# A change to a kernel

A Trainium2 kernel in raw Bass. Each change is traced through the code before it is run; then its result is given, and at the end why.

## The inputs

From the reference program:

~~~python
D_MODEL = 1024
BATCH = 1
SEQ = 1024
DEPTH = 1
CHUNK = 64
RNN_WIDTH = 1024
RNN_HEADS = 8
RNN_HEAD_DIM = RNN_WIDTH // RNN_HEADS
CONV_WIDTH = 4
LRU_C = 8.0
SGU_WIDTH = 1024
SGU_GROUPS = 8
SGU_GROUP_DIM = SGU_WIDTH // SGU_GROUPS
SGU_BLOCK = 2 * CHUNK
D_FF = 3 * D_MODEL
FFN_CONV_WIDTH = 3
N_BRANCHES = 2
N_MOD = 6
EPS = 1e-6
IN_COLS = 2 * RNN_WIDTH + 2 * SGU_WIDTH + N_BRANCHES * D_MODEL
kernel_name = "hybrid_rglru_sgu_convffn_block"
_drawn_inputs = setup_inputs
def setup_inputs(seed: int = 0) -> dict:
    key = jax.random.key(seed)
    ks = jax.random.split(key, 26)
    def nrm(k, shape, scale):
        return jax.random.normal(k, shape, jnp.float32) * scale
    a_c = jax.random.uniform(ks[12], (DEPTH, RNN_WIDTH), jnp.float32, 0.9, 0.999)
    s = a_c ** (1.0 / LRU_C)
    lru_lambda = jnp.log(s) - jnp.log1p(-s)
    return {
        "x": nrm(ks[0], (BATCH, SEQ, D_MODEL), 1.0),
        "c": nrm(ks[1], (BATCH, D_MODEL), 1.0),
        "w_ada": nrm(ks[2], (DEPTH, D_MODEL, N_MOD * D_MODEL), D_MODEL ** -0.5),
        "b_ada": nrm(ks[3], (DEPTH, N_MOD * D_MODEL), 0.02),
        "norm_mix_g": 1.0 + nrm(ks[4], (DEPTH, D_MODEL), 0.05),
        "w_in": nrm(ks[5], (DEPTH, D_MODEL, IN_COLS), D_MODEL ** -0.5),
        "rnn_conv_w": nrm(ks[6], (DEPTH, CONV_WIDTH, RNN_WIDTH), CONV_WIDTH ** -0.5),
        "rnn_conv_b": nrm(ks[7], (DEPTH, RNN_WIDTH), 0.02),
        "lru_w_a": nrm(ks[8], (DEPTH, RNN_HEADS, RNN_HEAD_DIM, RNN_HEAD_DIM), RNN_HEAD_DIM ** -0.5),
        "lru_b_a": nrm(ks[9], (DEPTH, RNN_WIDTH), 0.02),
        "lru_w_x": nrm(ks[10], (DEPTH, RNN_HEADS, RNN_HEAD_DIM, RNN_HEAD_DIM), RNN_HEAD_DIM ** -0.5),
        "lru_b_x": nrm(ks[11], (DEPTH, RNN_WIDTH), 0.02),
        "lru_lambda": lru_lambda,
        "sgu_ln_g": 1.0 + nrm(ks[13], (DEPTH, SGU_WIDTH), 0.05),
        "sgu_ln_b": nrm(ks[14], (DEPTH, SGU_WIDTH), 0.02),
        "sgu_w_s": nrm(ks[15], (DEPTH, SGU_GROUPS, SGU_BLOCK, SGU_BLOCK), SGU_BLOCK ** -0.5),
        "sgu_b_s": 1.0 + nrm(ks[16], (DEPTH, SGU_GROUPS, SGU_BLOCK), 0.1),
        "w_branch_a": nrm(ks[17], (DEPTH, RNN_WIDTH, D_MODEL), RNN_WIDTH ** -0.5),
        "w_branch_b": nrm(ks[18], (DEPTH, SGU_WIDTH, D_MODEL), SGU_WIDTH ** -0.5),
        "w_out": nrm(ks[19], (DEPTH, D_MODEL, D_MODEL), D_MODEL ** -0.5),
        "norm_ffn_g": 1.0 + nrm(ks[20], (DEPTH, D_MODEL), 0.05),
        "w_up": nrm(ks[21], (DEPTH, D_MODEL, 2 * D_FF), D_MODEL ** -0.5),
        "ffn_conv_w": nrm(ks[22], (DEPTH, FFN_CONV_WIDTH, 2 * D_FF), FFN_CONV_WIDTH ** -0.5),
        "ffn_conv_b": nrm(ks[23], (DEPTH, 2 * D_FF), 0.02),
        "w_down": nrm(ks[24], (DEPTH, D_FF, D_MODEL), D_FF ** -0.5),
        "norm_final_g": 1.0 + nrm(ks[25], (D_MODEL,), 0.05),
    }
def setup_inputs(seed=0):
    import zlib
    import numpy as np
    out = dict(_drawn_inputs(seed))
    spreads = {}
    factors = {'lru_b_a': 38.301,
     'lru_b_x': 8.0,
     'sgu_ln_g': 6.996,
     'sgu_ln_b': 28.588,
     'ffn_conv_b': 6.072,
     'rnn_conv_b': 3.577,
     'sgu_b_s': 3.564,
     'norm_ffn_g': 2.725}
    for name, (base, spread) in spreads.items():
        noise = np.random.default_rng([zlib.crc32(name.encode()), seed]).standard_normal(out[name].shape)
        drawn = base * np.exp(spread * noise) if base else spread * noise
        out[name] = __import__('jax').numpy.asarray(drawn.astype(out[name].dtype))
    for name, factor in factors.items():
        out[name] = (out[name] * factor).astype(out[name].dtype)
    return out
~~~

## The kernel

This version passes the check below. Parts that the changes do not touch are left out, as marked.

~~~python
from contextlib import ExitStack
import concourse.bass as bass
from concourse import mybir
F32 = mybir.dt.float32
F32R = mybir.dt.float32r
ALU = mybir.AluOpType
ACT = mybir.ActivationFunctionType
AX = mybir.AxisListType.X
P = 128
HALF = 512
EPS = 1e-6
LRU_C = 8.0
def build(nc, a, out):
    _, S, D = a["x"].shape
    KT = D // P
    NB = S // P
# ... lines 17 to 19 left out
    assert S == 2 * HALF and KT == 8 and G == KT and FT % KT == 0 and a["lru_w_a"].shape[2] == P
# ... lines 21 to 31 left out
    for t, rows in enumerate(ROWS):
        at = 0
        for name, n in rows:
# ... lines 35 to 54 left out
    with ExitStack() as ctx:
# ... lines 56 to 59 left out
        TILE = 4 * S
        OFF = {}
        at = BASE
        for name, size in (("H", 8 * 2 * TILE), ("Y", 8 * 2 * TILE), ("X", 8 * TILE),
                           ("WRAW", 2 * TILE), ("WSP", 4 * TILE), ("T", 4 * TILE), ("BD", 3 * KB),
# ... lines 65 to 68 left out
        def place(name, shape, dt, region, offset=0):
            return nc.alloc_sbuf_tensor_at(name, [P] + shape, dt, offset=OFF[region] + offset)
        QUAD = 8 * HALF * 4
        KH = KT // 2
        HALF_OP = KH * P * 4
        def quad(name, region, offset):
            return place(name, [2, KH, HALF], F32R, region, offset)
        yq = place("yq", [4, 2, KH, HALF], F32R, "Y")
        b11, b21, b22, b12 = (yq[:, i, :, :, :] for i in range(4))
        t1q, t2q, t3q = (quad(n, "H", i * QUAD) for i, n in enumerate(("t1q", "t2q", "t3q")))
        t4q = quad("t4q", "Y", 3 * QUAD)
        t1w, t2w, t3w = (place(n, [KH, HALF], F32, "H", i * QUAD + QUAD // 2) for i, n in enumerate(("t1w", "t2w", "t3w")))
        raw = [place(f"raw{i}", [KH, P], F32, r, o) for i, (r, o) in enumerate(
            [("WRAW", i * HALF_OP) for i in range(4)] + [("T", 0), ("T", HALF_OP)])]
        wop = [place(f"wop{i}", [2, KH, P], F32R, "WSP", 2 * i * HALF_OP) for i in range(4)]
        snap_p1 = place("snap_p1", [HALF], F32, "T", 3 * TILE)
        snap_p5 = place("snap_p5", [HALF], F32, "T", 3 * TILE + 4 * HALF)
        snap_u2 = place("snap_u2", [HALF], F32, "BD")
        snap_u2r = place("snap_u2r", [HALF], F32, "T", 2 * TILE)
        xtok = place("xtok", [NB, D], F32, "Y")
        ada_w = [place(f"ada_w{i}", [KT, HALF], F32, r, o * QUAD) for i, (r, o) in enumerate(
            [("H", 0), ("Y", 3), ("H", 1), ("Y", 2)])]
        x0T = place("x0T", [KT, S], F32, "H", 2 * QUAD)
        tn = place("tn", [KT, S], F32, "X")
        sq0 = place("sq0", [S], F32, "T", 1 * TILE)
        prow = place("prow", [4, P], F32, "T", 2 * TILE)
        diag0 = place("diag0", [NB, P], F32, "T", 3 * TILE)
        mod_row = place("mod_row", [HALF], F32, "T", 2 * TILE + 4 * HALF)
        rbc0 = place("rbc0", [S], F32, "T", 1 * TILE)
        part_acc = [place(f"part_acc{i}", [HALF], F32, r, o + i % 2 * 4 * HALF) for i, (r, o) in enumerate(
            [("WSP", 3 * TILE), ("WSP", 3 * TILE), ("T", 3 * TILE), ("T", 3 * TILE)])]
        xc_split = place("xc_split", [2, S], F32R, "X")
        xc = [place(f"xc{i}", [S], F32, "X", (3 - i) * TILE) for i in range(2)]
        gg = [place(f"gg{i}", [S], F32, "X", (4 + i) * TILE) for i in range(2)]
        th, m2 = (place(n, [S], F32, "X", (6 + i) * TILE) for i, n in enumerate(("th", "m2")))
        la_a = place("la_a", [S], F32, "H", 3 * QUAD)
        ti = [place(f"ti{i}", [S], F32, "H", 3 * QUAD + (1 + i) * TILE) for i in range(2)]
        bd_raw = place("bd_raw", [2, P], F32, "BD")
        bd_split = place("bd_split", [2, 2, P], F32R, "BD", 2 * P * 4)
        vv = place("vv", [KT, S], F32, "X")
        tg = [place(f"tg{i}", [S], F32, "T", (1 + i) * TILE) for i in range(2)]
        ws_raw = place("ws_raw", [G, P], F32, "T", 1 * TILE)
        vstage = place("vstage", [G, P], F32, "H", 3 * QUAD)
        sbias = place("sbias", [G, P], F32, "H", 3 * QUAD + TILE)
        vhat = place("vhat", [G, P], F32, "H", 3 * QUAD + 2 * TILE)
        wsT = place("wsT", [G, P], F32, "H", 3 * QUAD + 3 * TILE)
        ya_split = place("ya_split", [KT, 2, S], F32R, "H")
        ya_raw = [place("ya_raw0", [KH, S], F32, "H", 3 * QUAD), place("ya_raw1", [KH, S], F32, "Y")]
        yb_split = [place(f"yb_split{k}", [2, S], F32R, "Y", ((1 + k // 2) % 4) * QUAD + k % 2 * 2 * TILE) for k in range(KT)]
        merged_split = place("merged_split", [KT, 2, S], F32R, "H")
        xT = place("xT", [KT, S], F32, "X")
# ... lines 120 to 127 stand in the diff
        n22, n12 = (place(n, [KH, HALF], F32, "H", (i + 1) * QUAD) for i, n in enumerate(("n22", "n12")))
        HID_AT = [("H", 3 * QUAD), ("H", 3 * QUAD + QUAD // 2), ("T", TILE), ("H", 0)]
        hid = [place(f"hid{i}", [2, S], F32R, r, o) for i, (r, o) in enumerate(HID_AT)]
        hidw = [place(f"hidw{i}", [2, S], F32, r, o) for i, (r, o) in enumerate(HID_AT)]
        part_b = [place(f"part_b{i}", [2, HALF], F32R, r, o) for i, (r, o) in enumerate(HID_AT)]
        part_t = [place(f"part_t{i}", [2, HALF], F32R, r, o) for i, (r, o) in enumerate(HID_AT)]
        raw_t = [place(f"raw_t{i}", [2, HALF], F32, r, o) for i, (r, o) in enumerate(HID_AT)]
        part_3 = [place(f"part_3{i}", [2, HALF], F32R, r, o + TILE) for i, (r, o) in enumerate(HID_AT)]
        DK = 2
        D_SIZE = 2 * DK * HALF * 4
# ... lines 138 to 140 left out
        dq = [place(f"dq{i}", [2, DK, HALF], F32, r, o * D_SIZE) for i, (r, o) in enumerate(D_AT)]
        q = place("q", [S], F32, "T", 3 * TILE)
        sq = place("sq", [S], F32, "Y", 3 * QUAD)
        diag = place("diag", [NB, P], F32, "Y", 3 * QUAD + TILE)
        n11_rows, n21 = place("n11_rows", [KH, S], F32, "H", 3 * QUAD), place("n21", [KH, HALF], F32, "T", TILE)
        n11 = n11_rows[:, :, 0:HALF]
        qf = place("qf", [S], F32, "H", QUAD)
        sqf = [place(f"sqf{i}", [HALF], F32, "H", QUAD + TILE + i * 4 * HALF) for i in range(4)]
        fin = place("fin", [KT, S], F32, "Y")
        otok = place("otok", [NB, D], F32, "Y", 8 * TILE)
# ... lines 151 to 188 left out
        ps = [ctx.enter_context(nc.psum_tensor(f"ps{i}", [P, 2, HALF], F32)) for i in range(4)]
# ... lines 190 to 199 left out
        vch, silu_t, cact_ready, lam_e, lru_consts = (sem(x) for x in ("vector_step", "silu_t", "cact_ready", "lam_e", "lru_consts"))
# ... lines 201 to 203 left out
        u_made, sum_hi, sum_lo = sem("u_made"), sem("sum_hi"), sem("sum_lo")
# ... lines 205 to 212 left out
        tg_ready, tg_spilled, tg_back = sem("tg_ready"), [sem(f"tg_spilled{i}") for i in range(2)], [sem(f"tg_back{i}") for i in range(2)]
# ... lines 214 to 219 left out
        yb_hi, yb_lo, ma_done, mb_done, mg_hi, mg_lo = (
            sem(x) for x in ("yb_hi", "yb_lo", "ma_done", "mb_done", "mg_hi", "mg_lo"))
# ... lines 222 to 229 left out
        dsh_ready, t_made = sem("dsh_ready"), sem("t_made")
# ... lines 231 to 234 left out
        block_landed = [sem(f"block_landed{i}") for i in range(7)]
        tile_done, down_used, fin_ready, sqf_ready, qf_added = (
            sem(x) for x in ("tile_done", "down_used", "fin_ready", "sqf_ready", "qf_added"))
        o_psum, o_act, o_dve, stored = (sem(x) for x in ("o_psum", "o_act", "o_dve", "stored"))
        H = [slice(h * HALF, (h + 1) * HALF) for h in range(2)]
        HB = NB // 2
        SEQ = [("G", 0), ("G", 1)] + [("R", m) for m in range(KT)] + [("ZV", i) for i in range(4)]
        SEQ += [("G", g) for g in range(2, KT)] + [(kind, i) for kind in ("ZU", "A", "B", "O") for i in range(4)]
        NF = len(SEQ)
# ... lines 244 to 249 stand in the diff
        SEQ += [("M", 0)] + [("D", (KT // 2) * c + i) for c in range(len(CHUNKS)) for i in range(KT // 2)] + [("L", 0)]
        PLAIN = 2
        LATE = (PLAIN + 1, PLAIN + 3)
        ND = KT + KT * len(CHUNKS)
        assert CHUNKS[-1][1] == NP
        AT = {item: pos for pos, item in enumerate(SEQ)}
        BANKS = [(ps[2], ps[1]), (ps[0], ps[3])]
        V_BLOCK = {AT["G", 2 + b] if b < 6 else AT["ZU", b - 6]: b for b in range(NB)}
        ADA_AT = {AT["A", 1]: 0, AT["A", 2]: 1, AT["B", 0]: 2, AT["B", 1]: 3}
        SUMS_AT = {AT["A", 2]: 0, AT["A", 3]: 1, AT["B", 1]: 2, AT["B", 3]: 3}
# ... lines 260 to 263 left out
        def left_of(item):
            if item[0] in "ML":
                return [f"D{i}" for i in range(4)]
            if item in (("U", 0), ("B", 3)):
# ... lines 268 to 277 left out
        for item in SEQ:
# ... lines 279 to 292 left out
            for i, name in enumerate(names):
# ... lines 294 to 305 left out
        NB3, N3 = first_op["B", 3], first_op["O", 3]
# ... lines 307 to 309 left out
        HI_ORDER = ("b11", "t1", "t2", "t3", "b21", "t4", "b22")
        LO_ORDER = ("b11", "t1", "t3", "b21", "t2", "t4", "b22")
        BLOCK_ORDER = ("b11", "t1", "t2", "b22", "t3", "b21", "t4")
        PLACE_OF = {"b11": (0, 1), "t1": (0, 2), "b21": (0, 3), "t4": (0, 4), "t2": (1, 1), "b22": (1, 2), "t3": (2, 1)}
        PER_PAIR = (4, 2, 1)
        def hi_made(j, part):
            return part_hi, 7 * j + HI_ORDER.index(part) + 1
        def lo_made(j, part):
            return part_lo, 7 * j + LO_ORDER.index(part) + 1
        def raw_made(j, part):
            return part_raw, 4 * j + ("t1", "t2", "t3", "t4").index(part) + 1
# ... lines 321 to 323 left out
        def prev_unit(pos, kind, back=1):
            return SEQ[pos - back][1] if pos >= back and SEQ[pos - back][0] == kind else None
        def outputs_read(pos, tile):
# ... lines 327 to 331 left out
            if kind in ("ZV", "ZU", "A", "B"):
                return {"ZV": zv_ready, "ZU": zu_ready, "A": ma_done, "B": mb_done}[kind], 2 * u + tile + 1
# ... lines 334 to 340 left out
        def branch_end(kind, t):
            n0 = first_op[kind, t // 2]
            return used_at[n0 + (2 + t % 2 if (kind, t // 2) == ("B", 3) else 2 * (t % 2) + 1)]
        x_keep = nc.dram_tensor("x_keep", (P, KT, S), F32, kind="Internal").ap()
        ya_keep = nc.dram_tensor("ya_keep", (P, KT, S), F32, kind="Internal").ap()
        hid_keep = nc.dram_tensor("hid_keep", (P, 7, 2, FT // 2, HALF), F32, kind="Internal").ap()
        gate_keep = nc.dram_tensor("gate_keep", (P, 2 * KT, S), F32, kind="Internal").ap()
        block = ctx.enter_context(nc.Block())
        @block.sync
        def _(sp):
# ... lines 351 to 358 left out
            def load_modulation(p):
                c0 = (D if p in SCALE_PARTS else 0) + p // 2 * HALF
                for i, k in enumerate((slice(0, KH), slice(KH, KT))):
                    sp.dma_start(ada_w[p][:, k, :], w_ada[:, k, c0:c0 + HALF]).then_inc(ada_landed[p][i], 16)
            def weights(pos, start=0, stop=4):
                kind, u = item = SEQ[pos]
                for name, slot, freed_by in loads[item][start:stop]:
                    if freed_by is not None:
                        sp.wait_ge(f_lo, freed_by + 1)
                    if kind in "ML":
                        i = int(name[1])
                        src = w_down[:, 2 * NP + (2 if kind == "L" else 0) + i % 2, i // 2 * HALF:(i // 2 + 1) * HALF]
# ... lines 371 to 375 left out
                    else:
                        row, half = int(name[1]) - 1, int(name[2]) - 1
                        w, c0 = {"R": (w_in, row * D + u * P), "ZU": (w_in, 2 * D + (2 * u + row) * P),
                                 "ZV": (w_in, 3 * D + (2 * u + row) * P), "G": (w_in, 4 * D + (2 * (u if u > 1 else name[0] == "B") + row) * P),
                                 "A": (w_pa, (u + KH * row) * P), "B": (w_pb, (u + KH * row) * P),
# ... lines 381 to 388 left out
            def spill_gate(g, s):
                sp.wait_ge(tg_ready, 2 * g + s + 1)
                place_of = int((g, s) == (0, 1)) if g < 2 else s
                sp.dma_start(gate_keep[:, 2 * g + s, :], tg[place_of][:, :]).then_inc(tg_spilled[place_of], 16)
            def gate_back(i):
                for s in range(2):
# ... lines 395 to 397 left out
                    else:
                        sp.wait_ge(ma_done if i <= 4 else mb_done, 2 * (i - 1) % KT + s + 1)
                    sp.dma_start(tg[s][:, :], gate_keep[:, KT * (i // KH) + i % KH + KH * s, :]).then_inc(tg_back[s], 16)
            def ada_pieces(e, start, stop):
                ring = ada_ring[e // 2]
                for k in range(start, stop):
# ... lines 404 to 407 left out
                    elif e == 2:
                        sp.wait_ge(*used_at[first_op["B", 0] - 1])
# ... lines 410 to 430 left out
            for pos in range(2, NF):
# ... lines 432 to 473 left out
                if SEQ[now] == ("O", 0):
                    sp.wait_ge(spilled, 16)
                    sp.wait_ge(mg_lo, KT)
                    for i, (ks, part) in enumerate(((slice(0, 2), "t3"), (slice(2, KH), "t3_last"), (slice(KH, KT), "t4_last"))):
                        sp.wait_ge(sum_lo, IN_LO + O_ORDER.index(part) + 1)
                        sp.dma_start(xT[:, ks, :], x_keep[:, ks, :]).then_inc(x_landed[i], 16)
            def part_to_dram(j, part):
# ... lines 481 to 485 left out
                sp.dma_start(hid_keep[:, BLOCK_ORDER.index(part), :, j, :], src[:, :, :].bitcast(F32)).then_inc(part_out[kind], 16)
# ... lines 487 to 537 left out
        def _(pool):
# ... lines 539 to 543 left out
            def weight_sums(item, parts=(0, 1)):
# ... lines 545 to 547 left out
                if 0 in parts:
# ... lines 549 to 552 left out
                    nc.gpsimd.tensor_tensor(s1, a21, a22, ALU.add).then_inc(s_made, 1)
# ... lines 554 to 578 left out
            for i in range(2 * KT - 1):
# ... lines 580 to 584 left out
                else:
                    pool.wait_ge(qf_added, i)
                    nc.gpsimd.tensor_tensor(qf[:, H[h]], qf[:, H[h]], sqf[i % 4][:, :], ALU.add).then_inc(qf_added, 1)
        @block.tensor
        def _(pe):
# ... lines 590 to 739 left out
            def plain_unit(banks, n0, right, free, k_sem=None):
                for s, psum in enumerate(banks):
# ... lines 742 to 757 left out
            FIRST = BANKS[0] + BANKS[1]
# ... lines 759 to 796 left out
            def between(pos, w):
                past = BANKS[(pos - 1) % 2]
# ... lines 799 to 830 left out
            for pos in range(2, AT["A", 0]):
                unit(pos, 0 if pos == 2 else None, between)
            def branch_free(pos):
                def free(s):
                    set_free(pos, s)
                    if s == 1 and pos in SUMS_AT:
# ... lines 837 to 839 left out
                        column_sums(ada_acc[e // 2], KT, BANKS[(pos - 1) % 2][0][:, 0, 0:KT]).then_inc(ada_psum, 1)
# ... lines 841 to 847 left out
            for i in range(4):
                pos = AT["A", i]
                plain_unit(BANKS[pos % 2], first_op["A", i], branch_a, branch_free(pos), ya_lo if i == 0 else None)
            for i in range(3):
                pos = AT["B", i]
                plain_unit(BANKS[pos % 2], first_op["B", i], branch_b, branch_free(pos), yb_lo if i == 0 else None)
            def last_branch(pos):
                banks, free = BANKS[pos % 2], branch_free(pos)
# ... lines 856 to 873 left out
                        branch_tile(s, k)
            last_branch(AT["B", 3])
            def merged_block(row, column):
                return merged_split[:, row * KH:row * KH + KH, :, H[column]].rearrange("p k x t -> p x k t")
            def part_ready(part):
                return sum_lo, IN_LO + O_ORDER.index(part) + 1
            def proj_unit(pos):
                act_t, val_t = BANKS[pos % 2]
                i, n0, snaps = SEQ[pos][1], first_op[SEQ[pos]], 3 * block_unit[SEQ[pos]]
                rows = [None] * 7
# ... lines 884 to 890 stand in the diff
                set_free(pos, 0)
                product7(act_t[:, 1, :], n0 + 1, to1q, False, rows[1])
                pe.wait_ge(snapped, snaps + 1)
                product7(val_t[:, 0, :], n0 + 2, to2q, True, rows[2])
                pe.wait_ge(snapped, snaps + 2)
                product7(act_t[:, 1, :], n0 + 3, merged_block(1, 1), True, rows[3])
                pe.wait_ge(snapped, snaps + 3)
                product7(val_t[:, 0, :], n0 + 4, to3q, True, rows[4])
                product7(act_t[:, 0, :], n0 + 5, merged_block(1, 0))
                pe.wait_ge(joined, snaps + 2)
                product7(val_t[:, 0, :], n0 + 6, to4q, True, rows[6])
            for i in range(3):
                proj_unit(AT["O", i])
# ... lines 904 to 922 left out
            def first_sums():
                pe.wait_ge(mb_done, KT)
# ... lines 925 to 932 left out
            def second_unit(pos):
                pe.wait_ge(norm_lo, 3 * KT)
                pe.wait_ge(x2_ready, KT)
                plain_unit(BANKS[pos % 2], first_op[SEQ[pos]], normed, lambda s: None)
            def first_unit():
                left = (b11, b21)
                pe.wait_ge(x2_half, 2)
                for k in range(KT):
# ... lines 941 to 945 left out
                    for s, psum in enumerate(BANKS[0]):
# ... lines 947 to 954 left out
                for k, s in turns:
                    if s == 0:
                        pe.wait_ge(norm_lo, 2 * KT + k + 1)
                    done = three(BANKS[0][s][:, 1, :], wop[(NU + 2 * (k // KH) + s) % 4], k % KH, right[k // KH], k % KH,
# ... lines 959 to 961 left out
            LB, OB = BANKS[(len(SEQ) - 1) % 2], BANKS[len(SEQ) % 2]
            OUT_BANK = (OB[0], OB[1], LB[0], OB[0], OB[1], LB[0], LB[1], OB[0])
            quarter = [LB[0][:, 0, :], LB[0][:, 1, :], LB[1][:, 0, :], LB[1][:, 1, :]]
            def middle_down(m, pos):
                n0 = first_op["M", 0]
                bank = BANKS[pos % 2][m % 2]
# ... lines 968 to 1010 left out
            def out_block(i):
# ... lines 1012 to 1018 left out
                elif i > 2:
                    freed = i - OUT_BANK[:i][::-1].index(psum)
# ... lines 1021 to 1045 left out
        def _(act):
            epsc = eps_t[:, 0:1]
            def hi(n):
                slot, landed, count = slot_of[n]
                act.wait_ge(landed, count)
                if n >= 4:
                    act.wait_ge(*used_at[n - 4])
                nc.scalar.activation(wop[n % 4][:, 0, 0:depth[n], :], raw[slot][:, 0:depth[n], :], ACT.Copy).then_inc(f_hi, 1)
            def snap(pos, i):
                act_t, val_t = BANKS[pos % 2]
                base = 3 * block_unit[SEQ[pos]]
                u2 = snap_u2r if pos <= AT["ZV", 0] else snap_u2
                p1, p5 = (snap_o1, snap_o5) if SEQ[pos][0] == "O" else (snap_p1, snap_p5)
# ... lines 1059 to 1065 stand in the diff
                    act.wait_ge(tg_spilled[1], 16)
                nc.scalar.activation(dst[:, :], src, ACT.Copy).then_inc(snapped, 1)
            def param_copy(t):
                n = sum(n for _, n in ROWS[t])
                nc.scalar.activation(pc[:, t * P:t * P + n], ps[0][:, min(t, 1), t * P:t * P + n], ACT.Copy)\
                    .then_inc(param_col, 1)
            for c in range(4):
                act.wait_ge(x_landed[c], 16)
                for i in (2 * c, 2 * c + 1):
                    if i:
# ... lines 1076 to 1102 left out
            def norm_high(k):
                act.wait_ge(tn_ready, k + 1)
                nc.scalar.activation(yq[:, 0:4:3, 0, k, :] if k < KH else yq[:, 1:3, 0, k - KH, :],
                                     tn[:, k, :].rearrange("p (h t) -> p h t", t=HALF), ACT.Identity,
                                     bias=mod[:, k:k + 1]).then_inc(norm_hi, 1)
            u_of = ((t1q, t1w[:, :, :], 1), (t2q, t2w[:, :, :], 2), (t3q, tn[:, 0:KH, H[1]], 4), (t4q, tn[:, KH:KT, H[0]], 3))
            def u_high(i):
# ... lines 1110 to 1116 left out
                if i in (0, 3):
                    nc.scalar.activation(dst[:, 0, :, :], src, ACT.Copy).then_inc(sum_hi, 1)
                else:
                    for k in range(KH):
                        bias = mod[:, KH + k:KH + k + 1] if i == 1 else dsh1[:, k:k + 1]
                        nc.scalar.activation(dst[:, 0, k, :], src[:, k, :], ACT.Identity, bias=bias).then_inc(sum_hi, 1)
# ... lines 1123 to 1142 left out
            def gate_tanh(pos, s):
# ... lines 1144 to 1158 left out
                nc.scalar.activation(tg[place_of][:, :], flat(BANKS[pos % 2][s]), ACT.Tanh, scale=0.5).then_inc(tg_ready, 1)
# ... lines 1160 to 1165 left out
            def conv_start(pos):
# ... lines 1167 to 1172 left out
                nc.scalar.activation(xc[m % 2][:, :], flat(BANKS[pos % 2][0]), ACT.Identity, bias=C("rnn_conv_b", m),
                                     scale=C("rnn_conv_w", (CW - 1) * KT + m)).then_inc(tap0, 1)
            def gate_gelu(pos):
# ... lines 1176 to 1179 left out
                nc.scalar.activation(gg[m % 2][:, :], flat(BANKS[pos % 2][1]), ACT.Gelu_apprx_tanh).then_inc(gelu_done, 1)
# ... lines 1181 to 1220 left out
            def v_gelu(pos, s):
# ... lines 1222 to 1230 left out
                nc.scalar.activation(vv[:, m, :], flat(BANKS[pos % 2][s]), ACT.Gelu_apprx_tanh).then_inc(zv_ready, 1)
# ... lines 1232 to 1240 left out
            def u_gelu(pos, s):
# ... lines 1242 to 1247 left out
                nc.scalar.activation(tg[s][:, :], flat(BANKS[pos % 2][s]), ACT.Gelu_apprx_tanh).then_inc(zu_ready, 1)
# ... lines 1249 to 1271 left out
            for pos in range(2, AT["A", 0]):
# ... lines 1273 to 1276 left out
                for w in range(7):
                    if w in (1, 2, 3):
                        snap(pos, w - 1)
# ... lines 1280 to 1298 left out
                    if w == 3:
# ... lines 1300 to 1306 left out
                        if SEQ[pos] == ("ZV", 1):
                            act.wait_ge(ws_psum, 1)
                            nc.scalar.activation(wsT[:, :, :], blocks(BANKS[(pos - 1) % 2][0]), ACT.Copy).then_inc(ws_ready, 1)
# ... lines 1310 to 1319 left out
                    if m is not None and w == 4:
                        gate_pair(m, BANKS[(pos - 1) % 2])
# ... lines 1322 to 1326 left out
            def merged_high(t):
                act.wait_ge(mb_done, t + 1)
# ... lines 1329 to 1332 left out
                nc.scalar.activation(merged_split[:, row_of(t), 0, :], xT[:, row_of(t), :], ACT.Copy).then_inc(mg_hi, 1)
            for pos in range(AT["A", 0], AT["B", 3]):
                kind, i = SEQ[pos]
                n0 = first_op[kind, i]
                for w in range(4):
# ... lines 1338 to 1345 left out
                    if kind == "B" and i and w == 0:
                        merged_high(2 * i - 2)
                        merged_high(2 * i - 1)
            to_of = {"t1": (to1q[:, :, 0:KH - 1, :], xT[:, 0:KH - 1, H[0]]), "t1_last": (to1q[:, :, KH - 1, :], xT[:, KH - 1, H[0]]),
                     "t2": (to2q[:, :, 0:KH - 1, :], xT[:, KH:KT - 1, H[1]]), "t2_last": (to2q[:, :, KH - 1, :], to2_last[:, :]),
                     "t3": (to3q[:, :, 0:KH - 1, :], xT[:, 0:KH - 1, H[1]]), "t3_last": (to3q[:, :, KH - 1, :], xT[:, KH - 1, H[1]]),
                     "t4": (to4q[:, :, 0:KH - 1, :], xT[:, KH:KT - 1, H[0]]), "t4_last": (to4q[:, :, KH - 1, :], xT[:, KT - 1, H[0]])}
            to_sum = {"t1_last": O_SUMS - 3, "t2_last": O_SUMS - 2, "t3_last": O_SUMS - 1, "t4_last": O_SUMS}
            def to_high(part):
                dst, src = to_of[part]
                act.wait_ge(t_made, to_sum[part] if part in to_sum else O_SUMS - 4)
                if part in ("t1", "t2"):
                    act.wait_ge(*used_at[NB3 + 1])
                if part in ("t3", "t4"):
                    act.wait_ge(*used_at[NB3 + 3])
                nc.scalar.activation(dst[:, 0], src, ACT.Copy).then_inc(sum_hi, 1)
# ... lines 1362 to 1365 left out
            hi(NB3 + 5)
            to_high("t1")
            to_high("t2")
            hi(NB3 + 6)
            merged_high(6)
            to_high("t1_last")
            def proj_square(m):
                act.wait_ge(x2_ready, m + 1)
                if m:
                    act.wait_ge(q2_added, m)
# ... lines 1376 to 1387 stand in the diff
                to_high("t4")
                to_high("t4_last")
                hi(n0 + 6)
            for i in range(3):
                pos = AT["O", i]
                n0 = first_op["O", i]
                if i == 0:
                    first_proj(pos, n0)
                for w in range(4 if i == 0 else 0, 7):
                    if w in (1, 2, 3):
                        snap(pos, w - 1)
# ... lines 1399 to 1404 left out
            def square(m, h, read, added, done):
                act.wait_ge(read, added)
                nc.scalar.activation(sq[:, H[h]], xT[:, m, H[h]], ACT.Square).then_inc(done, 1)
# ... lines 1408 to 1441 left out
            def tap(u, s, pos):
# ... lines 1443 to 1449 left out
                elif u >= 3:
                    act.wait_ge(*part_landed((u - 3) // 2, "b22" if (u - 3) % 2 else "t4" if s else "t3"))
# ... lines 1452 to 1454 left out
                nc.scalar.activation(hidw[slot][:, 1 - s, :], flat(BANKS[pos % 2][s]), ACT.Identity, bias=C("ffn_conv_b", f),
# ... lines 1456 to 1464 left out
            def part_high(j, part):
# ... lines 1466 to 1470 left out
                elif part == "t1":
                    act.wait_ge(*raw_made(j, "t1"))
                    dst, src = part_b[a], raw_t[a][:, 1, :]
                elif part == "t2":
                    act.wait_ge(*raw_made(j, "t2"))
                    dst, src = part_t[b], raw_t[b][:, 1, :]
                elif part == "t3":
                    act.wait_ge(*raw_made(j, "t3"))
                    dst, src = part_3[a], ga[:, H[1]]
                elif part == "b21":
                    act.wait_ge(*part_landed(j, "t1"))
                    dst, src = part_b[a], gb[:, H[0]]
                elif part == "t4":
                    act.wait_ge(*raw_made(j, "t4"))
                    act.wait_ge(*part_landed(j, "b21"))
                    dst, src = part_b[a], gb[:, H[0]]
                else:
                    act.wait_ge(*part_landed(j, "t2"))
                    dst, src = part_t[b], gb[:, H[1]]
                nc.scalar.activation(dst[:, 0, :], src, ACT.Copy).then_inc(part_hi, 1)
            def t_high(i):
# ... lines 1492 to 1497 left out
                nc.scalar.activation(dst[:, 0, :, :], src[:, :, :], ACT.Copy).then_inc(sum_hi, 1)
# ... lines 1499 to 1513 left out
            for pos in range(NF + PLAIN, len(SEQ) - 1):
# ... lines 1515 to 1525 left out
                for w in range(7):
                    if w in (1, 2, 3) and not (w == 2 and (kind, u) == ("U", PLAIN)):
                        snap(pos, w - 1)
                    if kind == "U":
                        if w == 0:
                            tap(u - 1, 1, pos - 1)
                        if w == 1 and u == PLAIN:
                            t_high(3)
                            snap(pos, 1)
                        if w == 1:
                            gelu(u - 1)
                        if u >= 2 * NP + 1:
                            if w == 5:
                                hid_high(u - 1)
                            if u == 2 * NP + 1 and w in (0, 3, 6):
                                part_high(j, {0: "b21", 3: "t4", 6: "b22"}[w])
                        elif u == PLAIN:
                            if w == 2:
                                part_high(j, "t1")
                        elif u % 2:
                            if u == PLAIN + 1 and w == 1:
                                part_high(j, "t3")
# ... lines 1548 to 1551 left out
                            if w == t4_at:
                                part_high(j, "t4")
# ... lines 1554 to 1568 left out
            def finish(i):
# ... lines 1570 to 1573 left out
                nc.scalar.activation(sqf[i % 4][:, :], xT[:, m, H[h]], ACT.Square).then_inc(sqf_ready, 1)
# ... lines 1575 to 1596 left out
        def _(dve):
            V = nc.vector
            steps = [0]
            def step_number(ins):
                steps[0] += 1
                ins.then_inc(vch, 1)
                return steps[0]
            def step(ins):
                dve.wait_ge(vch, step_number(ins))
# ... lines 1606 to 1610 left out
            def join(pos, i):
# ... lines 1612 to 1621 left out
                V.tensor_tensor(out_b, in_b, kept[:, :], ALU.add).then_inc(joined, 1)
# ... lines 1623 to 1657 left out
            def mod_pieces(p, ks):
                acc, mine = part_acc[p], [k for k in range(KT) if k not in PE_ROWS[p]]
                for k in ks:
# ... lines 1661 to 1663 left out
                    else:
                        ins = V.scalar_tensor_tensor(acc[:, :], ada_w[p][:, k, :], cact[:, k:k + 1], acc[:, :], ALU.mult, ALU.add)
# ... lines 1666 to 1691 left out
            def norm_low(k):
                dve.wait_ge(norm_hi, k + 1)
                low = yq[:, 0:4:3, :, k, :] if k < KH else yq[:, 1:3, :, k - KH, :]
                V.scalar_tensor_tensor(low[:, :, 1, :], tn[:, k, :].rearrange("p (h t) -> p h t", t=HALF), mod[:, k:k + 1],
                                       low[:, :, 0, :].bitcast(F32), ALU.add, ALU.subtract).then_inc(norm_lo, 1)
# ... lines 1697 to 1699 left out
            def u_low(i):
                dst, src = u_of[i]
                if i in (0, 3):
                    dve.wait_ge(sum_hi, 1 if i == 0 else 2 + KH)
# ... lines 1704 to 1707 left out
                else:
                    for k in range(KH):
                        bias = mod[:, KH + k:KH + k + 1] if i == 1 else dsh1[:, k:k + 1]
                        dve.wait_ge(sum_hi, (KH + 1) * (i - 1) + k + 2)
# ... lines 1712 to 1784 left out
            def decay_square(m):
                dve.wait_ge(th_ready, m + 1)
                V.scalar_tensor_tensor(m2[:, :], m2[:, :], 1.0, th[:, :], ALU.add, ALU.mult).then_inc(m2_ready, 1)
# ... lines 1788 to 1791 left out
            def scan(m):
                dve.wait_ge(tail_step, m + 1)
                V.tensor_tensor_scan(ti[m % 2][:, :], la_a[:, :], ti[m % 2][:, :], 0.0, ALU.mult, ALU.add).then_inc(scanned, 1)
# ... lines 1795 to 1804 left out
            def mix_out(b, bank):
# ... lines 1806 to 1808 left out
                V.tensor_tensor(vv[:, :, b * P:(b + 1) * P], blocks(bank), sbias[:, :, :], ALU.add).then_inc(mixed_ready, 1)
            def mix_bias(bank):
                dve.wait_ge(r_psum, 1)
                dve.wait_ge(ws_landed, 32)
                for g in range(G):
                    last = V.scalar_tensor_tensor(sbias[:, g, :], blocks(bank)[:, g, :], C("sgu_ln_b", g), sbias[:, g, :],
                                                  ALU.mult, ALU.add)
                last.then_inc(sbias_ready, 1)
            def yb_mul(m):
                dve.wait_ge(mixed_ready, NB)
                dve.wait_ge(zu_ready, m + 1)
                V.tensor_tensor(vv[:, m, :], vv[:, m, :], tg[m % 2][:, :], ALU.mult).then_inc(yb_ready, 1)
# ... lines 1821 to 1828 left out
            for pos in range(2, AT["A", 0]):
# ... lines 1830 to 1833 left out
                past = BANKS[(pos - 1) % 2]
# ... lines 1835 to 1873 left out
            def ada_piece(e, k):
# ... lines 1875 to 1880 left out
                else:
                    dve.wait_ge(ring_used, KT * e + k)
                    V.scalar_tensor_tensor(acc[:, :], w[:, :], cact[:, k:k + 1], acc[:, :], ALU.mult, ALU.add)\
# ... lines 1884 to 1887 left out
            def mod_part(e, bank):
                dve.wait_ge(ada_psum, e + 1)
                V.tensor_tensor(mod[:, (e + 2) * KT:(e + 3) * KT], bank[:, 0, 0:KT], C("b_ada", (e + 2) * KT, KT), ALU.add)\
                 .then_inc(mod_ready, 1)
            def gate_a(t):
                m = row_of(t)
                dve.wait_ge(*branch_end("A", t))
                dve.wait_ge(tg_back[t % 2], 16 * (t // 2 + 1))
                dve.wait_ge(yb_lo, m + 1)
                V.scalar_tensor_tensor(xT[:, m, :], tg[t % 2][:, :], 1.0, flat(BANKS[AT["A", t // 2] % 2][t % 2]),
                                       ALU.add, ALU.mult).then_inc(ma_done, 1)
            def gate_b(t):
                m = row_of(t)
                dve.wait_ge(*branch_end("B", t))
                dve.wait_ge(tg_back[t % 2], 16 * (KT // 2 + t // 2 + 1))
                if t:
                    dve.wait_ge(mb_done, t)
                step(V.scalar_tensor_tensor(mt[:, :], tg[t % 2][:, :], 1.0, flat(BANKS[AT["B", t // 2] % 2][t % 2]),
                                            ALU.add, ALU.mult))
                dve.wait_ge(ma_done, t + 1)
                V.tensor_tensor(xT[:, m, :], xT[:, m, :], mt[:, :], ALU.add).then_inc(mb_done, 1)
            def merged_low(t):
                dve.wait_ge(mg_hi, t + 1)
                V.tensor_tensor(merged_split[:, row_of(t), 1, :], xT[:, row_of(t), :],
                                merged_split[:, row_of(t), 0, :].bitcast(F32), ALU.subtract).then_inc(mg_lo, 1)
            def merged_sum(dst, left, right):
                V.tensor_tensor(dst, left, right, ALU.subtract).then_inc(t_made, 1)
            def pair_sums(k):
                upper, lower = xT[:, k, :], xT[:, KH + k, :]
                dve.wait_ge(mg_lo, 2 * k + 2)
# ... lines 1918 to 1924 left out
            for pos in range(AT["A", 0], AT["B", 3]):
                kind, i = SEQ[pos]
                n0 = first_op[kind, i]
                gate = gate_a if kind == "A" else gate_b
                for w in range(4):
# ... lines 1930 to 1935 left out
                    elif w == 0:
                        (gate_a if SEQ[pos - 1][0] == "A" else gate_b)(2 * SEQ[pos - 1][1] + 1)
                    lo(n0 + w + 3)
                    if kind == "B" and i and w == 2:
# ... lines 1940 to 1943 left out
                    if w == 2 and pos in SUMS_AT:
                        mod_part(SUMS_AT[pos], BANKS[(pos - 1) % 2][0])
# ... lines 1946 to 1950 left out
                    if SEQ[pos] == ("B", 2) and w >= 2:
                        ada_piece(3, 2 * w)
                        ada_piece(3, 2 * w + 1)
                    if w == 2 and not (kind == "B" and i):
                        gate(2 * i)
                    if kind == "B" and i and w == 0:
# ... lines 1957 to 1959 left out
            to_of = {"t1": (to1q[:, :, 0:KH - 1, :], xT[:, 0:KH - 1, H[0]]), "t1_last": (to1q[:, :, KH - 1, :], xT[:, KH - 1, H[0]]),
                     "t2": (to2q[:, :, 0:KH - 1, :], xT[:, KH:KT - 1, H[1]]), "t2_last": (to2q[:, :, KH - 1, :], to2_last[:, :]),
                     "t3": (to3q[:, :, 0:KH - 1, :], xT[:, 0:KH - 1, H[1]]), "t3_last": (to3q[:, :, KH - 1, :], xT[:, KH - 1, H[1]]),
                     "t4": (to4q[:, :, 0:KH - 1, :], xT[:, KH:KT - 1, H[0]]), "t4_last": (to4q[:, :, KH - 1, :], xT[:, KT - 1, H[0]])}
            def proj_sums(i, part):
# ... lines 1965 to 1967 left out
                if part == 0:
# ... lines 1969 to 1971 left out
                    V.tensor_tensor(s1, a21, a22, ALU.add).then_inc(s_made, 1)
                    dve.wait_ge(at["A11"][1], at["A11"][2])
                    dve.wait_ge(s_made, made + 1)
                    V.tensor_tensor(a21, a11, a21, ALU.subtract).then_inc(s_made, 1)
                elif part == 1:
                    dve.wait_ge(f_lo, n0 + 1)
                    dve.wait_ge(s_made, made + 2)
                    V.tensor_tensor(a11, s1, a11, ALU.subtract).then_inc(s_made, 1)
                else:
                    dve.wait_ge(f_lo, n0 + 2)
                    dve.wait_ge(at["A12"][1], at["A12"][2])
                    dve.wait_ge(s_made, made + 3)
# ... lines 1984 to 1990 stand in the diff
            merged_low(4)
            merged_low(5)
            pair_sums(2)
            proj_sums(0, 0)
            lo(NB3 + 4)
            proj_sums(0, 1)
            lo(NB3 + 5)
# ... lines 1998 to 2016 stand in the diff
                part = rs[:, HB * h:HB * h + HB]
                return V.reciprocal(part, part)
            def rms_diag(h):
                dve.wait_ge(ss_root, 1 + h)
                step(inverse_root(h))
                V.tensor_tensor(diag[:, HB * h:HB * h + HB, :], ident[:, :].unsqueeze(1).to_broadcast([P, HB, P]),
                                rs[:, HB * h:HB * h + HB].unsqueeze(2).to_broadcast([P, HB, P]), ALU.mult)\
                 .then_inc(diag_ready, 1)
            def add_square_half(h, squared, n_squared, added, n_added, done):
                dve.wait_ge(squared, n_squared)
                dve.wait_ge(added, n_added)
                V.tensor_tensor(q[:, H[h]], q[:, H[h]], sq[:, H[h]], ALU.add).then_inc(done, 1)
            def add_square(m):
                dve.wait_ge(sq2_ready, m + 1)
                if m == 0:
                    V.tensor_copy(q[:, :], sq_o[:, :]).then_inc(q2_added, 1)
                else:
                    dve.wait_ge(q2_added, m)
                    V.tensor_tensor(q[:, :], q[:, :], sq_o[:, :], ALU.add).then_inc(q2_added, 1)
            def proj_evict(pos, s):
# ... lines 2037 to 2042 left out
                V.scalar_tensor_tensor(xT[:, m, :], flat(BANKS[pos % 2][s]), g1h[:, m:m + 1], xT[:, m, :], ALU.mult, ALU.add)\
                 .then_inc(x2_ready, 1)
            def proj_half(s, h):
# ... lines 2046 to 2050 left out
                V.scalar_tensor_tensor(xT[:, m, H[h]], ps[s][:, h, :], g1h[:, m:m + 1], xT[:, m, H[h]],
                                       ALU.mult, ALU.add).then_inc(x2_ready if h else x2_half, 1)
            def first_proj(pos, n0):
                lo(n0 + 4)
                to_low("t3")
                to_low("t3_last")
                lo(n0 + 5)
                dve.wait_ge(mg_lo, KT)
                dve.wait_ge(t_made, O_SUMS - 2)
                merged_sum(xT[:, KT - 1, H[0]], xT[:, KT - 1, H[0]], to2_last[:, :])
                to_low("t4")
                join(pos, 0)
                join(pos, 1)
                to_low("t4_last")
# ... lines 2065 to 2067 left out
                step(modulation(s2, 4, "norm_ffn_g"))
# ... lines 2069 to 2073 left out
            for i in range(3):
                pos = AT["O", i]
# ... lines 2076 to 2088 left out
            proj_evict(AT["O", 2], 1)
# ... lines 2090 to 2102 left out
            def h2_scaled(n):
# ... lines 2104 to 2106 left out
                V.scalar_tensor_tensor(scaled_of(n), xT[:, k, H[h]], s2[:, k:k + 1], ps[3][:, h, :],
                                       ALU.mult, ALU.mult).then_inc(nt_ready, 1)
            def h2_lo(n):
# ... lines 2110 to 2112 left out
                V.scalar_tensor_tensor(piece[:, 1, k % KH, :], scaled_of(n),
                                       mod[:, 3 * KT + k:3 * KT + k + 1], piece[:, 0, k % KH, :].bitcast(F32),
                                       ALU.add, ALU.subtract).then_inc(norm_lo, 1)
# ... lines 2116 to 2156 left out
            def conv_tap(u, s, d, pos):
                dst, src = hidw[hid_slot(u)][:, 1 - s, :], flat(BANKS[pos % 2][s])
# ... lines 2159 to 2161 left out
                else:
                    dve.wait_ge(vch, conv_at[u, s])
                tap = V.scalar_tensor_tensor(dst[:, d:S], src[:, 0:S - d],
                                             C("ffn_conv_w01" if k < 2 else "ffn_conv_w2", k % 2 * 2 * FT + f), dst[:, d:S],
                                             ALU.mult, ALU.add)
                if d == 1:
                    conv_at[u, s] = step_number(tap)
# ... lines 2169 to 2180 left out
            def part_sum(j, part):
                a, b = hid_slot(2 * j), hid_slot(2 * j + 1)
                ga, gb = hidw[a][:, 1, :], hidw[b][:, 1, :]
                if part == "t1":
                    dve.wait_ge(*part_landed(j, "b11"))
                    dst, x, y = raw_t[a][:, 1, :], ga[:, H[1]], ga[:, H[0]]
                elif part == "t2":
                    dve.wait_ge(g_ready, 2 * j + 2)
                    dve.wait_ge(*raw_made(j, "t1"))
                    dst, x, y = raw_t[b][:, 1, :], gb[:, H[1]], raw_t[a][:, 1, :]
                elif part == "t3":
                    dve.wait_ge(*raw_made(j, "t1"))
                    dst, x, y = ga[:, H[1]], gb[:, H[1]], ga[:, H[1]]
                else:
                    dve.wait_ge(*raw_made(j, "t2"))
# ... lines 2196 to 2198 left out
            def part_low(j, part):
# ... lines 2200 to 2206 left out
                if part in ("t1", "t2"):
                    dve.wait_ge(*raw_made(j, "t2" if part == "t1" else "t4"))
                V.tensor_tensor(dst[:, 1, :], src, dst[:, 0, :].bitcast(F32), ALU.subtract).then_inc(part_lo, 1)
            def evict(pos, s):
# ... lines 2211 to 2215 left out
                V.scalar_tensor_tensor(xT[:, m, :], flat(BANKS[pos % 2][s]), mod[:, 5 * KT + m:5 * KT + m + 1],
                                       xT[:, m, :], ALU.mult, ALU.add).then_inc(down_used, 1)
            def middle_evict(m, pos):
                dve.wait_ge(tile_done, m + 1)
                V.scalar_tensor_tensor(xT[:, m, :], flat(BANKS[pos % 2][m % 2]), mod[:, 5 * KT + m:5 * KT + m + 1],
                                       xT[:, m, :], ALU.mult, ALU.add).then_inc(down_used, 1)
            def t_low(i):
                dst, src = ((t1q, t1w), (t2q, t2w), (t3q, t3w), (t4q, n21))[i]
                dve.wait_ge(sum_hi, IN_HI + O_PARTS + i + 1)
# ... lines 2225 to 2229 left out
            for k in range(KH):
                V.scalar_tensor_tensor(t2w[:, k, :], n22[:, k, :], mod[:, 3 * KT + KH + k:3 * KT + KH + k + 1],
                                       t1w[:, k, :], ALU.add, ALU.subtract).then_inc(t_made, 1)
            lo(NU + 5)
            dve.wait_ge(dsh_ready, 2)
            for k in range(KH):
                V.scalar_tensor_tensor(t3w[:, k, :], n22[:, k, :], dsh[:, k:k + 1], n12[:, k, :],
                                       ALU.add, ALU.subtract).then_inc(t_made, 1)
# ... lines 2238 to 2245 left out
            for k in range(KH):
                V.scalar_tensor_tensor(n21[:, k, :], n21[:, k, :], mod[:, 3 * KT + KH + k:3 * KT + KH + k + 1],
                                       t2w[:, k, :], ALU.add, ALU.subtract).then_inc(t_made, 1)
# ... lines 2249 to 2336 left out
            def last_evict(i):
                h, m = divmod(i, KT)
                dve.wait_ge(tile_done, KT + i + 1)
                V.scalar_tensor_tensor(xT[:, m, H[h]], quarter[i % 4], mod[:, 5 * KT + m:5 * KT + m + 1],
                                       xT[:, m, H[h]], ALU.mult, ALU.add).then_inc(down_used, 1)
# ... lines 2342 to 2356 left out
            V.tensor_tensor(qf[:, H[1]], qf[:, H[1]], sqf[(2 * KT - 1) % 4][:, :], ALU.add).then_inc(qf_added, 1)
# ... lines 2358 to 2377 left out
~~~

## The check

Each version is built for the chip and then run in the instruction-level simulator with its race detector on. The run must end, and the outputs must be finite and agree with the reference within bounds. A version can fail by a data race, a semaphore race, a deadlock, NaN or inf, wrong values, a read of memory that it has not written, or a refusal by the build. The simulator fills memory that was never written with NaN and refuses most reads of bytes that still belong to an earlier tile.

## Change 1, to the kernel above

~~~diff
--- before.py
+++ after.py
@@ -120,8 +120,8 @@
         mt = place("mt", [S], F32, "T", 3 * TILE)
         to1q, to2q, to3q, to4q = (quad(f"to{i + 1}q", "Y", at * QUAD) for i, at in enumerate((1, 2, 3, 0)))
         to2_last = place("to2_last", [HALF], F32, "T", 3 * TILE)
-        snap_o1, snap_o5 = (place(n, [HALF], F32, "T", 2 * TILE + i * 4 * HALF) for i, n in enumerate(("snap_o1", "snap_o5")))
-        sq_o = place("sq_o", [S], F32, "T", TILE)
+        snap_o1, snap_o5 = (place(n, [HALF], F32, "T", TILE + i * 4 * HALF) for i, n in enumerate(("snap_o1", "snap_o5")))
+        sq_o = place("sq_o", [S], F32, "T", 2 * TILE)
         ada_ring = [[place("ada_ring0", [D], F32, "X", 6 * TILE), place("ada_ring1", [D], F32, "T", 3 * TILE)],
                     [place(f"ada_ring{2 + i}", [D], F32, "H", 3 * QUAD + i * TILE) for i in range(2)]]
         ada_acc = [place("ada_acc0", [D], F32, "X", 7 * TILE), place("ada_acc1", [D], F32, "H", 3 * QUAD + 2 * TILE)]
@@ -244,6 +244,7 @@
         IN_HI, IN_LO = 2 + 2 * KH, 4
         O_SUMS, O_PARTS = 4 * KH, 8
         O_ORDER = ("t1", "t2", "t1_last", "t2_last", "t3", "t3_last", "t4", "t4_last")
+        O_HIGH = ("t1", "t2", "t1_last", "t3", "t2_last", "t3_last", "t4", "t4_last")
         SEQ += [("U", u) for u in range(FT)]
         NP = FT // 2 - 2
         CHUNKS = [(c, c + DK) for c in range(0, NP, DK)]
@@ -884,7 +885,7 @@
                 if i == 0:
                     rows = [{0: (mg_lo, KT - 3), KH - 1: (mg_lo, KT - 1)}]
                     rows += [{0: part_ready(t), KH - 1: part_ready(f"{t}_last")} for t in ("t1", "t2")]
-                    rows += [{0: (mg_lo, KT)}, {0: part_ready("t3"), KH - 1: part_ready("t3_last")}, None,
+                    rows += [{KH - 1: (mg_lo, KT)}, {0: part_ready("t3"), KH - 1: part_ready("t3_last")}, None,
                              {0: part_ready("t4_last")}]
                 set_free(pos, 1)
                 product7(val_t[:, 0, :], n0, merged_block(0, 0), False, rows[0])
@@ -1059,7 +1060,7 @@
                 dst, src = ((p1, val_t[:, 0, :]), (p5, act_t[:, 1, :]), (u2, val_t[:, 0, :]))[i]
                 act.wait_ge(*used_at[first_op[SEQ[pos]] + i])
                 if SEQ[pos] == ("O", 0) and i == 0:
-                    act.wait_ge(mb_done, KT)
+                    act.wait_ge(mb_done, KT - 1)
                 if base:
                     act.wait_ge(joined, base - (0, 1, 2)[i])
                 elif i == 2:
@@ -1376,12 +1377,12 @@
                 nc.scalar.activation(sq_o[:, :], xT[:, m, :], ACT.Square).then_inc(sq2_ready, 1)
             def first_proj(pos, n0):
                 hi(n0 + 3)
+                snap(pos, 0)
+                to_high("t3")
                 to_high("t2_last")
-                snap(pos, 0)
+                snap(pos, 1)
                 merged_high(7)
                 hi(n0 + 4)
-                to_high("t3")
-                snap(pos, 1)
                 to_high("t3_last")
                 hi(n0 + 5)
                 snap(pos, 2)
@@ -1984,7 +1985,7 @@
                     V.tensor_tensor(s1, a12, a11, ALU.subtract).then_inc(s_made, 1)
             def to_low(part):
                 dst, src = to_of[part]
-                dve.wait_ge(sum_hi, IN_HI + O_ORDER.index(part) + 1)
+                dve.wait_ge(sum_hi, IN_HI + O_HIGH.index(part) + 1)
                 V.tensor_tensor(dst[:, 1], src, dst[:, 0].bitcast(F32), ALU.subtract).then_inc(sum_lo, 1)
             gate_b(5)
             lo(NB3 + 3)
@@ -1998,19 +1999,29 @@
             proj_sums(0, 2)
             mod_part(3, BANKS[(AT["B", 3] - 1) % 2][0])
             to_low("t1")
-            to_low("t2")
             gate_b(6)
             lo(NB3 + 6)
+            to_low("t2")
             merged_low(6)
             dve.wait_ge(mg_lo, KT - 1)
             merged_sum(xT[:, KH - 1, H[0]], xT[:, KH - 1, H[1]], xT[:, KH - 1, H[0]])
-            gate_b(7)
-            dve.wait_ge(mb_done, KT)
+            last_psum = BANKS[AT["B", 3] % 2][1]
+            def last_gated(h):
+                return step_number(V.scalar_tensor_tensor(mt[:, H[1]], tg[1][:, H[h]], 1.0, last_psum[:, h, :], ALU.add, ALU.mult))
+            dve.wait_ge(*branch_end("B", KT - 1))
+            dve.wait_ge(tg_back[1], 16 * KT)
+            dve.wait_ge(mb_done, KT - 1)
+            gated = last_gated(1)
+            to_low("t1_last")
+            dve.wait_ge(vch, gated)
+            step(V.tensor_tensor(xT[:, KT - 1, H[1]], xT[:, KT - 1, H[1]], mt[:, H[1]], ALU.add))
             dve.wait_ge(t_made, O_SUMS - 3)
             merged_sum(to2_last[:, :], xT[:, KT - 1, H[1]], xT[:, KH - 1, H[0]])
-            to_low("t1_last")
+            gated = last_gated(0)
+            to_low("t2_last")
+            dve.wait_ge(vch, gated)
+            V.tensor_tensor(xT[:, KT - 1, H[0]], xT[:, KT - 1, H[0]], mt[:, H[1]], ALU.add).then_inc(mb_done, 1)
             lo(NB3 + 7)
-            to_low("t2_last")
             merged_sum(xT[:, KH - 1, H[1]], xT[:, KT - 1, H[1]], xT[:, KH - 1, H[1]])
             merged_low(7)
             def inverse_root(h):
~~~

### Trace

1. Hunks in order.
 - Placement: `snap_o1`/`snap_o5` move from T+2·TILE to T+TILE, `sq_o` from T+TILE to T+2·TILE.
 - `O_HIGH` is a new order list.
 - PE `rows[3]` of O0 waits `(mg_lo, KT)` at key KH-1 instead of 0.
 - ACT `snap` for O0, i=0, waits `mb_done` 7 instead of 8.
 - ACT `first_proj`: snap 0, t3, t2_last, snap 1, merged_high(7), hi(n0+4), t3_last.
 - DVE `to_low` counts `sum_hi` by `O_HIGH`.
 - DVE tail: `to_low("t2")` moves after `lo(NB3+6)`, and `gate_b(7)` is opened up into two halves through `mt[:, H[1]]`.

2. T addresses. TILE is 4096 bytes. raw4/raw5 end at 4096, tg0 is 4096..8191, tg1 is 8192..12287, and mt is 12288..16383 with to2_last on its first 2048. New snap_o1 is 4096..6143, snap_o5 6144..8191 (both under tg0), and sq_o is exactly tg1. The total does not change and nothing touches raw5.

3. Does snap_o1 overwrite tg0 while it is needed? The last tg0 reader is `gate_b(6)` (t%2=0), in a `step` that DVE waits for before the add that brings `mb_done` to 7. ACT waits `mb_done, KT - 1` = 7. The last DMA into tg0 was waited for in `gate_b(6)` by `tg_back[0]`. snap 1 writes snap_o5 later on the same ACT queue, behind that wait. The reduced count suits the new address; tg1, which is still in use, is no longer under the snaps.

4. sq_o lies on tg1, whose last reader is `last_gated(0)`. DVE waits `vch, gated` for it before the final add. ACT writes sq_o in the square path after `act.wait_ge(x2_ready, m + 1)`, and x2_ready comes from DVE evictions issued after that wait. Later tenants n21 and hid2 span 4096..12287, so they covered both old places as well. The evictions, joins and q sums come ahead of the normalisation that feeds n21; part of that code is left out, but the union of bytes to be freed is the same.

5. sum_hi order. ACT issues t1, t2, t1_last, then in first_proj t3, t2_last, t3_last, t4, t4_last. `O_HIGH` gives 1,2,3,4,5,6,7,8 in just that order. DVE waits +1 (t1), +2 (t2), +3 (t1_last), +5 (t2_last), +4 (t3, already passed), +6, +7, +8. Every count includes its own high part. The lows are issued t1, t2, t1_last, t2_last, t3, t3_last, t4, t4_last, which is `O_ORDER`, so PE's `part_ready` and the SP reload counts still hold.

6. t_made. Three pair sums give 12, then xT row 3 H0 = 13, to2_last = 14, row 3 H1 = 15, row 7 H0 = 16. `to_sum` asks 13, 14, 15, 16 for the lasts and 12 for t3, whose rows 0..2 are covered. t3's destination is guarded by `used_at[NB3 + 3]`. Moving it ahead of t2_last drops no wait.

7. The opened gate. `branch_end("B", 7)` is the original wait; `tg_back[1]` 16*KT = 128 equals 16*(4+3+1). `mb_done` 7 frees mt from gate_b(6)'s add. `last_psum` is tile 1 of B3, and `[:, h, :]` is flat half h. The first trip writes mt H1 from tg1 H1 and bank half 1; the row 7 H1 add waits for `gated` and is itself a `step`. The second trip writes mt H1 again after that step has read it. It reads tg1 H0 and bank half 0, and its add into row 7 H0 follows the vch wait. The result is the sum the old gate formed. Each instruction has at most one PSUM input, and ALU and shapes [P,512] match.

8. Is the removed `ma_done` 8 wait needed? Row 7 was written by gate_a(7). SP's `gate_back(4)`, s=1, waits ma_done 2*3+1+1 = 8 before refilling tg1, and gate_b(1) waited tg_back[1] at 80, which that refill supplies. The earlier write is therefore complete well before this read.

9. to2_last shares bytes with mt H0. `merged_sum(to2_last...)` is issued after mb_done 7, when mt H0 was last read. `last_gated(0)` writes only mt H1, so ACT's t2_last read and DVE's low are undisturbed. The sum reads row 7 H1, which the step has completed, and row 3 H0, for which t_made 13 is waited.

10. vch counts. Between each `last_gated` and its wait there is only a `to_low`, which increments sum_lo. The waited number is the latest count; no other increment can satisfy it.

11. mb_done 8 now marks only the H0 add. H1's add and both PSUM reads were already waited for by DVE, so merged_high(7) reads a complete row and PE consumers at 8 may take B3's tile. `merged_sum` 15 reads row 7 H1 and row 3 H1; the earlier row 3 H1 readers ended with mg_lo 7 and t_made 13. merged_low(7) waits mg_hi 8.

12. PE `rows[3]`. merged_block(1,1) takes rows 4..7. Gates 1, 3, 5 fill rows 4, 5, 6, so mg_lo 6 suffices for them, and rows[0] already waited 7 at KH-1. Row 7 is key 3, where mg_lo 8 now stands. Product n0+5 reads rows 4..7 after that wait. The body of `product7` is left out; the key form is the one used by its other rows.

13. Deadlock hunt.
 - DVE reaches to_low("t1_last") after t_made 13; ACT's high precedes first_proj.
 - DVE then issues t_made 14 and stops at sum_hi +5. ACT must pass hi(n0+3), snap 0 and t3. snap 0 needs product n0 (mg_lo 7 and lo(n0)=lo(NB3+4), both issued) and mb_done 7 (issued). t3 needs 12, t2_last needs 14. All are met.
 - DVE issues mb_done 8. ACT snap 1 needs product n0+1, hence t1_last low and lo(NB3+5), both earlier. merged_high(7) follows.
 - DVE's lo(NB3+7) needs hi(n0+3), which is past. Sum 15 then releases t3_last, and merged_low(7) releases PE n0+3. hi(n0+4) needs product n0.
 - PE n0+2 needs snap 1 and t2_last, both supplied. No cycle closes.

14. Moving to_low("t2") behind gate_b(6) and lo(NB3+6): gate_b(6) needs NB3+2 of B3 and lo needs ACT's hi(NB3+6), which follows only highs already possible. PE reads t2 no earlier than n0+2.

15. Weighing. No fault is found. The riskiest access is the early snap_o1 write over tg0, closed by `act.wait_ge(mb_done, KT - 1)`; next is the reuse of mt H1, closed by the `step` on the H1 add. What uncertainty remains lies in left-out bodies (`product7`, `set_free`, `join`). The forecast is that the version will pass.

Verdict before the run: it passes the check (chance of passing: 88 in 100).

### Result

The version passed the check.

## Why change 1 passed

A near version failed with a data race:

~~~text
RaceCondition: Single-core race (core 0)
WRITE(mt_120) without proper synchronization with prior op WRITE(to2_last_125) which is DVE instruction #615, but this WRITE is only synchronized with DVE instructions through #614.
Prior Instruction I-15210 : DVE TensorTensor wait:S[t_made]>=13 out=[dt.float32@to2_last_125_set:[[512, 128], [1, 512]]] in=[dt.float32@xT_119_set+7680:[[8192, 128], [1, 512]], dt.float32@xT_119_set+3072:[[8192, 128], [1, 512]]] op=AluOpType.subtract  update:S[t_made]++1
[cut]
~~~

From that version to this one:

~~~diff
--- before.py
+++ after.py
@@ -2008,5 +2008,5 @@
             last_psum = BANKS[AT["B", 3] % 2][1]
             def last_gated(h):
-                return step_number(V.scalar_tensor_tensor(mt[:, H[h]], tg[1][:, H[h]], 1.0, last_psum[:, h, :], ALU.add, ALU.mult))
+                return step_number(V.scalar_tensor_tensor(mt[:, H[1]], tg[1][:, H[h]], 1.0, last_psum[:, h, :], ALU.add, ALU.mult))
             dve.wait_ge(*branch_end("B", KT - 1))
             dve.wait_ge(tg_back[1], 16 * KT)
@@ -2021,5 +2021,5 @@
             to_low("t2_last")
             dve.wait_ge(vch, gated)
-            V.tensor_tensor(xT[:, KT - 1, H[0]], xT[:, KT - 1, H[0]], mt[:, H[0]], ALU.add).then_inc(mb_done, 1)
+            V.tensor_tensor(xT[:, KT - 1, H[0]], xT[:, KT - 1, H[0]], mt[:, H[1]], ALU.add).then_inc(mb_done, 1)
             lo(NB3 + 7)
             merged_sum(xT[:, KH - 1, H[1]], xT[:, KT - 1, H[1]], xT[:, KH - 1, H[1]])
~~~

The tight spot is the scratch half behind the opened last gate. `to2_last` is placed at T + 3·TILE for 2048 bytes, exactly `mt[:, H[0]]`. `merged_sum(to2_last[:, :], ...)` raises `t_made` to 14. DVE then issues `last_gated(0)` without waiting for 14, while `to_high("t2_last")`, `to_low("t2_last")` and the later `merged_sum(xT[:, KT - 1, H[0]], xT[:, KT - 1, H[0]], to2_last[:, :])` still need those bytes.

The near version wrote `mt[:, H[h]]`, so h = 0 landed on `to2_last`. Its message names the pair: WRITE(mt_120) against WRITE(to2_last_125), the subtract that waits `t_made` >= 13, with DVE ordered only through #614 and not #615. A wait for 14 alone would still have left the live value to be overwritten.

Here both trips use `mt[:, H[1]]`, the upper 2048 bytes. That half is reused safely: the row 7 H1 add that reads it is a `step`, so DVE waits for it before `last_gated(0)`; the final add waits `vch, gated`.

The rule comes from the message: a DVE write needs a wait or an explicit drain that covers an earlier DVE write to the same bytes. The Trainium skill's VectorE page treats a neighbouring case, the read-after-write: it says that the DRAIN does not make one safe on the same engine. The effect of the near version on a chip is not run; replaced `to2_last` values are likely.

The trace in hindsight. The forecast was right. Step 9 decided it: it finds that to2_last shares bytes with mt H0 and that "`last_gated(0)` writes only mt H1"; step 7 closes the reuse of H1. Step 15 ranks the snap_o1 write first, though the near run shows the mt half was the place that broke.

One statement is false. Step 13 says that PE n0+2 needs snap 1, but `pe.wait_ge(snapped, snaps + 1)` before that product is met by snap 0, and snap 1 is what n0+3 waits for with `snaps + 2`. The slip only asks for more than the code does, so the finding of no cycle stands. Recounted: `t_made` 13 to 16, `sum_hi` `IN_HI` + 4 for t3 and `IN_HI` + 5 for t2_last, `tg_back[1]` 128, `mb_done` 7 before snap 0.

Step 4 rests partly on left-out eviction and normalisation code, step 6 on the left-out part of `pair_sums`, step 12 on `product7`, step 13 on `set_free`. The pass settles these in the simulator only; the chip is not run.

To carry over. When a full-width operation is split into halves around another use of the scratch region, compare each half's byte range with every name placed there and still live, and check that the reused half's last read is waited for on the same engine.
